# A change to a kernel

A Trainium2 kernel in Tile. Each change is traced through the code before it is run; then its result is given, and at the end why.

## The inputs

From the reference program:

~~~python
D_MODEL = 1024
BATCH = 1
SEQ = 512
DEPTH = 1
DEC_BATCH = 1
DEC_SEQ = 512
PAST_LEN = 128
GRID_W = 64
P_DIM = 256
GLA_HEADS = 4
GLA_DK = 64
GLA_DV = 128
GLA_GATE_RANK = 16
GLA_TAU = 16.0
GLA_CHUNK = 64
ATTN_HEADS = 8
ATTN_KV_HEADS = 2
ATTN_DH = 64
Q_BLOCK = 128
ROPE_THETA = 10000.0
D_FF = 2816
LN_EPS = 1e-5
QK_EPS = 1e-6
GN_EPS = 1e-5
DEEPNORM_ALPHA = (2.0 * DEPTH) ** 0.25
DEEPNORM_BETA = (8.0 * DEPTH) ** -0.25
GLA_QK_W = GLA_HEADS * GLA_DK
GLA_V_W = GLA_HEADS * GLA_DV
ATTN_Q_W = ATTN_HEADS * ATTN_DH
ATTN_KV_W = ATTN_KV_HEADS * ATTN_DH
IN_SPLITS = (GLA_QK_W, GLA_QK_W, GLA_V_W, GLA_V_W, GLA_GATE_RANK, GLA_GATE_RANK, ATTN_Q_W, ATTN_KV_W, ATTN_KV_W)
D_IN = sum(IN_SPLITS)
MIX_W = GLA_V_W + ATTN_Q_W
kernel_name = "hymba_gla_axialrope_gqa_macaron_deepnorm_encoder"
_first_inputs = setup_inputs
_narrow_inputs = setup_inputs
~~~

The reference program's inputs, by name, type and shape:

~~~text
x_prompt: float32 [1, 512, 1024]
x_sample: float32 [1, 512, 1024]
p_prompt: float32 [1, 1, 512, 256]
p_sample: float32 [1, 1, 512, 256]
ffn1_wg: float32 [1, 1024, 2816]
ffn1_wu: float32 [1, 1024, 2816]
ffn1_wd: float32 [1, 2816, 1024]
ln1_g: float32 [1, 1024]
ln1_b: float32 [1, 1024]
w_in: float32 [1, 1024, 2336]
gla_w2f: float32 [1, 16, 256]
gla_b2f: float32 [1, 256]
gla_w2b: float32 [1, 16, 256]
gla_b2b: float32 [1, 256]
gla_gn_g: float32 [1, 128]
q_norm_g: float32 [1, 64]
k_norm_g: float32 [1, 64]
w_out: float32 [1, 1024, 1024]
ln2_g: float32 [1, 1024]
ln2_b: float32 [1, 1024]
ffn2_wg: float32 [1, 1024, 2816]
ffn2_wu: float32 [1, 1024, 2816]
ffn2_wd: float32 [1, 2816, 1024]
ln3_g: float32 [1, 1024]
ln3_b: float32 [1, 1024]
w_pg: float32 [1, 1024, 1024]
b_pg: float32 [1, 1024]
w_pe: float32 [1, 256, 1024]
~~~

## The kernel

This version passes the check below. Parts that the changes do not touch are left out, as marked.

~~~python
from contextlib import ExitStack
import numpy as np
import concourse.bass as bass
import concourse.tile as tile
from concourse import mybir
F32 = mybir.dt.float32
F32R = mybir.dt.float32r
U32 = mybir.dt.uint32
I32 = mybir.dt.int32
AF = mybir.ActivationFunctionType
ALU = mybir.AluOpType
AX = mybir.AxisListType
ALPHA = 2.0 ** 0.25
LN_EPS = 1e-5
QK_EPS = 1e-6
GN_EPS = 1e-5
NT = 4
NKT = 8
PASSES = [(kt, 0, b) for kt in range(NKT) for b in range(2)] + [(kt, 1, 0) for kt in range(NKT)]
NFT = 22
FC = 2
HEADS = 8
GH = 4
PLAN = dict(s0=102,
# ... lines 25 to 28 left out
            A=(157, 159, 160),
# ... lines 30 to 32 left out
NP = NFT // 2
NQ = 2 * NP
LEAD = 2
ORDER = (0, 1, 4, 5, 6, 3, 2)
GROUPS = ((0, 1, 4), (5, 6, 7), (8, 9, 10))
TAIL = (2, 3)
PARTS = ((0, 0), (0, 1), (1, 0))
LOW_UP = (1, 5, 2)
LOW_DOWN = (0, 1, 6, 2)
def up_order():
    two = lambda p, k: [(2 * p, k), (2 * p + 1, k)]
    out = []
    for p in range(LEAD):
        out += two(p, 0) + two(p, 1)
    for p in range(NP):
        more = LEAD <= p + 1 < NP
        out += two(p, 4) + two(p, 5) + (two(p + 1, 0) if more else []) + two(p, 6)
        out += (two(p + 1, 1) if more else []) + two(p, 3) + two(p, 2)
    return out
class Layer:
    def __init__(self, tc, ctx, d, outs):
        self.tc, self.nc, self.d, self.outs = tc, tc.nc, d, outs
        P = lambda name, bufs, **k: ctx.enter_context(tc.tile_pool(name=name, bufs=bufs, **k))
# ... lines 56 to 63 left out
        self.pd = P("pd", 4, space=bass.MemoryType.PSUM)
# ... lines 65 to 69 left out
    def const(self, name, shape, dt=F32):
        t = self.cp.tile(list(shape), dt, name="c_" + name)
        self.nc.sync.dma_start(t, self.d[name])
        return t
    def consts(self, hp):
        nc = self.nc
        C = lambda n, shape, dt=F32: self.cp.tile(list(shape), dt, name="c_" + n)
        def tmp(n, shape):
            t = hp.tile([128, 2, 512], F32R, tag="h", name=n).bitcast(F32).rearrange("p a n -> p (a n)")
            t = t[:, :int(np.prod(shape[1:]))]
            return t.rearrange("p (a b c) -> p a b c", a=4, b=2) if len(shape) == 4 else \
                t.rearrange("p (a b) -> p a b", a=4) if len(shape) == 3 else t
        self.U = self.const("U", (128, 2, 132))
        self.mask = self.const("mask", (128, 2, 128), U32)
# ... lines 84 to 102 left out
    def small(self, n, tag):
        return self.sp.tile([128, n], F32, tag=tag, name=tag)
    def bank_m(self):
        return self.pm.tile([128, 512], F32, tag="pm", name="pm")
    def bank_d(self):
        return self.pd.tile([128, 512], F32, tag="pd", name="pd")
    def split(self, raw, hi, lo, eng=None):
        nc = self.nc
        nc.scalar.activation(hi, raw, AF.Copy)
        (eng or nc.vector).tensor_tensor(lo, raw, hi.bitcast(F32), ALU.subtract)
    def plan(self, srcs):
        self.queue += [src.rearrange("p a n -> p (a n)") if len(src.shape) == 3 else src for src in srcs]
    def raw(self, src):
        self.turn ^= 1
        pool = self.rx if self.rx is not None and self.turn else self.rp
        r = pool.tile([128, 1024], F32, tag="raw", name="raw")
        n = src.shape[1]
        self.nc.sync.dma_start(r[:, :n], src)
        return r[:, :n]
    def piece(self, src, place=None, eng=None):
        w = place() if place else self.wp.tile([128, 2, 512], F32R, tag="w", name="w")
        n = src.shape[1]
        self.split(src, w[:, 0, :n], w[:, 1, :n], eng or self.nc.gpsimd)
        return w
    def prefetch(self):
        while len(self.ready) < 4 and (self.raws or self.queue):
            r = self.raws.pop(0) if self.raws else self.raw(self.queue.pop(0))
            n = r.shape[1] // 2
            self.ready += [self.piece(r[:, :n]), self.piece(r[:, n:])]
        while len(self.raws) < 3 and self.queue:
            self.raws.append(self.raw(self.queue.pop(0)))
    def next_w(self):
        self.prefetch()
        return self.ready.pop(0)
    def expln(self, out, in_, func, **k):
        if self.table is None:
            return self.nc.scalar.activation(out, in_, func, **k)
        with self.tc.issue_after(self.table):
            self.lastx = self.nc.scalar.activation(out, in_, func, **k)
            return self.lastx
    def rsqrt(self, v, n, tag):
        nc = self.nc
        t = self.small(n, tag + "a")
        y = self.small(n, tag + "y")
        self.expln(t, v, AF.Ln)
        self.expln(y, t, AF.Exp, scale=-0.5)
        a = self.small(n, tag + "a")
        nc.vector.scalar_tensor_tensor(a, v, -0.5, y, ALU.mult, ALU.mult)
        nc.vector.tensor_tensor(a, a, y, ALU.mult)
        nc.vector.scalar_tensor_tensor(y, a, 1.5, y, ALU.add, ALU.mult)
        return y
# ... lines 154 to 168 left out
    def x_tiles(self, x3, have=()):
        X = dict(have)
        if not X:
            X["raw"] = self.rest()
        for k in (0, 1, 3):
            if k not in X:
                X[k] = self.xp.tile([128, 4, 2, 512], F32R, tag="x", name=f"X{k}")
        for k in (4, 5, 6):
            X[k] = x3.tile([128, 4, 2, 512], F32R, tag=f"x{k}", name=f"X{k}")
        return X
    def rest(self):
        return self.xp.tile([128, 8, 512], F32, tag="x", name="rest")
    def last_x(self, X, src):
        X[2] = self.xp.tile([128, 4, 2, 512], F32R, tag="x", name="X2")
        for k in range(4):
            self.split(src(k), X[2][:, k, 0], X[2][:, k, 1])
    def load_x(self, X):
        nc = self.nc
        sub = lambda o, x, y: nc.vector.tensor_tensor(o, x, y, ALU.subtract)
        raw = {}
        def get(s, k):
            if s == 0:
                raw[0, k] = self.yp.tile([128, 2, 512], F32, tag="y", name="rawx")
            else:
                raw[1, k] = X["raw"][:, 2 * k:2 * k + 2]
            if (s, k) == (0, 0):
                for a in range(2):
                    nc.sync.dma_start(raw[0, 0][:, a], self.d["xT"][s, :, a])
            else:
                nc.sync.dma_start(raw[s, k], self.d["xT"][s, :, 2 * k:2 * k + 2])
        def put(src, i, c):
            t = X[i][:, 2 * c:2 * c + 2]
            self.split(src, t[:, :, 0], t[:, :, 1])
        def s1(c):
            sub(raw[0, c], raw[0, c], raw[1, c])
            nc.vector.tensor_tensor(raw[1, c], raw[1, c], raw[1, 2 + c], ALU.add)
            put(raw[1, c], 4, c)
        def s2(c):
            sub(raw[1, c], raw[1, 2 + c], raw[0, c])
            put(raw[1, c], 5, c)
        def s4():
            for c in range(2):
                sub(raw[0, 2 + c], raw[0, 2 + c], raw[1, c])
            self.last_x(X, lambda k: raw[0, 2 + k // 2][:, k % 2])
        return dict(get=get, first=lambda k: put(raw[0, k], k // 2, k % 2), s1=s1, s2=s2,
                    s3=lambda c: put(raw[0, c], 6, c), a22=lambda c: put(raw[1, 2 + c], 3, c), s4=s4)
    def w_ops(self, b11, b12, b21, b22, place=None):
        def op(i, src, *pre):
            def f(sums=None, low=None):
                for o, x, y in pre:
                    (sums or self.nc.gpsimd).tensor_tensor(o(), x(), y(), ALU.subtract)
                return self.piece(src(), place, low)
            return i, f
        return dict([op(0, b11), op(1, b21), op(4, b11, (b11, b12, b11)), op(5, b11, (b11, b22, b11)),
                     op(6, b12, (b12, b22, b12)), op(3, b21, (b21, b21, b11)), op(2, b22)])
    def need(self, keys, ahead):
        while self.todo and (any(k not in self.W for k in keys) or len(self.W) < ahead):
            key, f = self.todo.pop(0)
            if key is None:
                f()
            else:
                self.W[key] = f()
    def up_work(self, i, X):
        R, ops = {}, {}
        def load(q, e):
            def f():
                R[q, e] = self.raw(self.d[f"wgu{i}"][2 * (q // 2) + e, q % 2].rearrange("p k f -> p (k f)"))
            return None, f
# ... lines 237 to 240 left out
        def op(q, k):
            first = i == 1 and (q < 2 or (q < 4 and k < 2))
            return ("up", q, k), lambda: ops[q][k](v if first else None, v if first or k in LOW_UP else None)
# ... lines 244 to 271 left out
        def load(p, e):
            def f():
                if p in TAIL:
                    R[p, e] = spare(e)
                    self.nc.sync.dma_start(R[p, e], src(p, e))
                else:
                    R[p, e] = self.raw(src(p, e))
            return None, f
        low = lambda k: self.nc.vector if k in LOW_DOWN else None
        def op(p, k):
            return ("down", p, k), lambda: ops[p][k](None, low(k))
        def op_tail(p, k):
            def f():
                self.D[p, k] = ops[p][k](None, low(k))
            return None, f
# ... lines 287 to 301 left out
    def up(self, i, X, hs, early, side=()):
        nc = self.nc
        A, B, C, U, SG = {}, {}, {}, {}, {}
        add = lambda o, x, y: nc.vector.tensor_tensor(o, x, y, ALU.add)
        def half(n, q):
            if (n, q // 2) not in U:
                U[n, q // 2] = self.yp.tile([128, 2, 512], F32, tag="y", name="u")
            return U[n, q // 2][:, q % 2]
        def use(q, k, src, put=None):
            p, j = divmod(q, 2)
            if (p, k // 2) not in SG:
                SG[p, k // 2] = self.yp.tile([128, 2, 512], F32, tag="y", name="sg")
# ... lines 314 to 343 left out
        for n, (q, k) in enumerate(up_order()):
# ... lines 345 to 352 left out
            elif k == 4:
                C[q] = self.bank_d()
            bank = B[q] if k == 1 else C[q] if k in (4, 2) else A[q]
            for kt in range(4):
                for m, (a, b) in enumerate(PARTS):
                    nc.tensor.matmul(bank, w[:, a, kt * 128:(kt + 1) * 128], X[k][:, kt, b],
                                     start=(k in (0, 1, 4) and kt == 0 and m == 0), stop=(kt == 3 and m == 2),
                                     skip_group_check=k not in (0, 1, 4))
# ... lines 361 to 366 left out
    def h_ops(self, p, k, SG, hs):
# ... lines 368 to 370 left out
        def out(dst, src):
            n = src.shape[1]
            h = self.yp.tile([128, 2, 512], F32R, tag="y", name="hs")[:, :, :n]
            self.split(src, h[:, 0], h[:, 1])
            nc.sync.dma_start(dst, h.bitcast(F32))
        if p in TAIL:
# ... lines 377 to 381 left out
            return
        g, j = next((g, gr.index(p)) for g, gr in enumerate(GROUPS) if p in gr)
        to = lambda i: hs[g, i][:, j]
        if k == 0:
# ... lines 386 to 413 left out
    def big(self):
        self.XB.append(self.xp.tile([128, 4, 2, 512], F32R, tag="x", name="XB"))
        return self.XB[-1]
    def h_load(self, hs, n):
        g, k = divmod(n, 7)
        t = self.XB[n % 4] if n >= 4 else self.big()
        self.nc.sync.dma_start(t[:, 0:3].bitcast(F32), hs[g, ORDER[k]])
    def h_tail(self, hs, s):
        H = {}
        A, B = self.XB[1 - s if s == 0 else 2], self.XB[0 if s == 0 else 3]
        places = [A[:, 0], A[:, 1], A[:, 2], B[:, 0], B[:, 1], B[:, 2],
                  self.XB[1][:, 3] if s == 0 else self.wp.tile([128, 2, 512], F32R, tag="w", name="w")]
        for k, t in zip(ORDER, places):
            H[k] = t.rearrange("p a n -> p (a n)").rearrange("p (g h n) -> p g h n", g=2, h=2)
            self.nc.sync.dma_start(H[k].bitcast(F32), hs["t", s, k])
        return H
    def stat(self, s, t, dd):
        if s not in self.st:
            self.st[s] = self.sp.tile([128, NT, 2, 6], F32, tag="bn", name="bn", bufs=2)
        self.nc.vector.bn_stats(self.st[s][:, t, dd], self.Y[s, t][:, dd * 512:(dd + 1) * 512])
    def down(self, hs, hp, residual, ln):
        nc = self.nc
        GOES = {0: (0, 0), 1: (0, 0), 5: (0, 1), 4: (1, 1), 6: (1, 1), 3: (1, 0), 2: (0, 1)}
        touched, banks = set(), {}
        residual = list(residual)
        def evac(s, t, dd, bank):
            if (s, t) not in self.Y:
                self.Y[s, t] = self.yp.tile([128, 1024], F32, tag="y", name=f"Y{s}{t}")
            yv = self.Y[s, t][:, dd * 512:(dd + 1) * 512]
            if (s, t, dd) in touched:
                nc.vector.tensor_tensor(yv, yv, bank, ALU.add)
            else:
                touched.add((s, t, dd))
                nc.scalar.activation(yv, bank, AF.Copy)
        def product(k, H, D, nt, row, last=False):
            if k in (0, 4, 1):
                banks[k] = [(self.bank_m if k == 0 else self.bank_d)() for _ in range(nt)]
            b = banks[0] if k in (0, 5, 6, 3) else banks[1] if k == 1 else banks[4]
            m, n = GOES[k]
            for t in range(nt):
                for g, (h, d) in enumerate(zip(H, D)):
                    for x, (a, c) in enumerate(PARTS):
                        nc.tensor.matmul(b[t], h[:, a, t * 128:(t + 1) * 128], d[:, c],
                                         start=(k in (0, 4, 1) and g == 0 and x == 0),
                                         stop=(g == len(H) - 1 and x == 2), skip_group_check=k not in (0, 1, 4))
# ... lines 459 to 461 left out
                evac(s, tt, n, b[t])
                if last and k in (1, 6, 3, 2):
                    self.stat(s, tt, n)
                yield
        for n in range(21):
# ... lines 467 to 472 left out
            D = [self.W.pop(x) for x in keys]
            H = [self.XB[n % 4][:, j] for j in range(3)]
# ... lines 475 to 480 left out
        HT = [self.h_tail(hs, s) for s in range(2)]
        self.rx = None
        first = ln(0)
        for s in range(2):
            banks.clear()
            for k in ORDER:
                H = [HT[s][k][:, g] for g in range(2)]
                yield from product(k, H, [self.D[p, k] for p in TAIL], 2, lambda m, t: (s, 2 * m + t), True)
                if s == 1:
                    next(first, None)
            if s == 0:
                self.prefetch()
                next(first)
        for _ in ln(1):
            pass
    def spills(self, i):
        D = self.tc.dram_tile
        hs = {(g, k): D([128, 3, 2, 512], F32, name=f"hs{i}_{g}_{k}") for g in range(3) for k in range(7)}
        hs.update({("t", s, k): D([128, 2, 2, 256], F32, name=f"hs{i}_t{s}_{k}") for s in range(2) for k in range(7)})
        return hs
    def ffn(self, i, ysrc, ln, have=(), mid=None, side=lambda pool: ()):
        P = lambda name, bufs: self.tc.tile_pool(name=f"{name}{i}", bufs=bufs, reuse_waits="tile")
# ... lines 503 to 505 left out
        def place():
            if not tail_places:
                tail_places.extend(["h"] * 11 + ["x2", "x3", "w"])
            x = tail_places.pop(0)
            pool = self.hp if x == "h" else self.wp
            return self.XB[int(x[1])][:, 3] if x[0] == "x" else pool.tile([128, 2, 512], F32R, tag=x, name="dt")
        def spare(e):
            return self.hp.tile([128, 1024], F32, tag="h", name="dr")
        with P("x3", 1) as x3:
            X = self.XO = self.x_tiles(x3, have)
            self.todo = self.up_work(i, X) + self.down_work(i, place, spare)
            yield from self.up(i, X, hs, {1: lambda: [self.h_load(hs, n) for n in range(2)]}, side(x3))
        with P("hp", 13) as hp:
# ... lines 519 to 524 left out
            def res(s, t):
                r = hp.tile([128, 2, 512], F32R, tag="h", name="r").bitcast(F32).rearrange("p a n -> p (a n)")
                self.nc.sync.dma_start(r, ysrc(s, t))
                y = self.Y[s, t]
                self.nc.vector.scalar_tensor_tensor(y, r, 2.0 * ALPHA, y, ALU.mult, ALU.add)
            todo = [(4 if s == 0 else 6, lambda s=s, t=t: res(s, t)) for s in range(2) for t in range(NT)]
            yield from self.down(hs, hp, todo, ln)
    def row(self, i, j, t):
        src = self.d["lnw"][2 * (i - 1) + j:2 * (i - 1) + j + 1, :]
        self.nc.sync.dma_start(t, src.partition_broadcast(128).rearrange("p a n -> p (a n)"))
        return t
    def ln_scale(self, s, eps, fast=False):
        nc = self.nc
        mv = self.sp.tile([128, 2, NT], F32, tag="mv", name="mv", bufs=2)
        for t in range(NT):
            nc.vector.bn_aggr(mv[:, :, t], self.st[s][:, t])
        del self.st[s]
        v = self.small(NT, "lnv")
        nc.vector.tensor_scalar_add(v, mv[:, 1], eps)
        return mv[:, 0], (self.rsqrt if fast else self.rsqrt_dve)(v, NT, "ln")
    def ln_z(self, s, t, m, r):
        y = self.Y[s, t]
        self.nc.vector.tensor_scalar(y, y, m[:, t:t + 1], r[:, t:t + 1], op0=ALU.subtract, op1=ALU.mult)
    def affine(self, z, g, b):
        self.nc.vector.tensor_tensor(z, z, g, ALU.mult)
        self.nc.vector.tensor_tensor(z, z, b, ALU.add)
    def turn_k(self, s, i, k):
        nc = self.nc
        p = self.bank_d()
        for t in range(NT):
            nc.tensor.transpose(p[:, t * 128:(t + 1) * 128], self.Y[s, t][:, k * 128:(k + 1) * 128], self.ident)
        c = 16 * (i - 1) + k
        nc.scalar.activation(p, p, AF.Identity, scale=self.lnT[:, c:c + 1], bias=self.lnT[:, c + 8:c + 9])
        return p
    def flip(self, s, i, name, raw=None):
        nc = self.nc
        self.X[s] = [self.xp.tile([128, 4, 2, 512], F32R, tag="x", name=f"{name}{s}{j}") for j in range(2)]
        for k in range(8):
            p = self.turn_k(s, i, k)
            x = self.X[s][k // 4][:, k % 4]
            nc.scalar.activation(x[:, 0], p, AF.Copy)
            nc.vector.tensor_tensor(x[:, 1], p, x[:, 0].bitcast(F32), ALU.subtract)
            if raw is not None:
                nc.scalar.activation(raw[:, k], p, AF.Copy)
            yield
    def flip_second(self, s, i):
# ... lines 571 to 573 left out
        for k in range(4):
            p21 = self.turn_k(s, i, k)
            p22 = self.turn_k(s, i, k + 4)
            def put(j, src):
                x = X[j][:, k]
                nc.scalar.activation(x[:, 0], src, AF.Copy)
                nc.vector.tensor_tensor(x[:, 1], src, x[:, 0].bitcast(F32), ALU.subtract)
            a11, a12 = X["raw"][:, k], X["raw"][:, 4 + k]
            if k % 2 == 0:
                r = self.yp.tile([128, 2, 512], F32, tag="y", name="r22")
# ... lines 584 to 596 left out
    def tok_group(self, s, nq, width, kt0, evac):
        nc = self.nc
        banks = [self.bank_m() for _ in range(NT)]
        for q in range(nq):
            w = [self.next_w()[:, :, :width] for _ in range(2)]
            for t in range(NT):
                for a in range(2):
                    kt = kt0 + 2 * q + a
                    x = self.X[s][kt // 4][:, kt % 4]
                    for m, (i, j) in enumerate(((0, 0), (0, 1), (1, 0))):
                        nc.tensor.matmul(banks[t][:, :width], x[:, i, t * 128:(t + 1) * 128], w[a][:, j],
                                         start=(q == 0 and a == 0 and m == 0),
                                         stop=(q == nq - 1 and a == 1 and m == 2))
# ... lines 610 to 612 left out
class Middle:
    def __init__(self, L, ctx, h1):
        self.L, self.tc, self.nc, self.d = L, L.tc, L.nc, L.d
        tc = self.tc
        P = lambda name, bufs: ctx.enter_context(tc.tile_pool(name=name, bufs=bufs, reuse_waits="tile"))
# ... lines 618 to 630 left out
    def m8(self, name, shape, dt=F32):
        return self.p8.tile(list(shape), dt, tag="m8", name=name)
    def m2(self, name, dt=F32, shape=(128, 512)):
        return self.p2.tile(list(shape), dt, tag="m2", name=name)
    def ev(self, name):
        return self.ep.tile([128, 512], F32, tag="ev", name=name)
    def put(self, n, s, t, tl):
        self.nc.sync.dma_start(self.spill[n, s][t], tl)
    def g_gr(self, s):
        def evac(t, b):
            g = self.ev("gr")
            self.nc.scalar.activation(g, b, AF.Silu)
            self.put("G", s, t, g)
        return self.L.tok_group(s, 4, 512, 0, evac)
    def preload(self):
        name = "natural_log_exp_and_others"
        self.L.table = self.tc.keep_in_program_order(self.nc.scalar.preload_act_table_set(name)).ins
    def g_gv(self, s):
        def evac(t, b):
            g = self.ev("gv")
            self.nc.scalar.activation(g, b, AF.Copy)
            self.put("gv", s, t, g)
        return self.L.tok_group(s, 4, 512, 0, evac)
    def g_gqk(self, s):
        nc, L = self.nc, self.L
        for u in range(4):
            w = [L.next_w().rearrange("p h (k f) -> p h k f", k=4) for _ in range(2)]
            p = L.bank_m()
            for kt in range(NKT):
                x = L.X[s][kt // 4][:, kt % 4]
                for m, (a, b) in enumerate(((0, 0), (0, 1), (1, 0))):
                    nc.tensor.matmul(p, w[kt // 4][:, a, kt % 4], x[:, b], start=(kt == 0 and m == 0),
                                     stop=(kt == NKT - 1 and m == 2))
                if kt == NKT - 1:
# ... lines 665 to 668 left out
    def rms(self, ss, n, div, eps, tag):
        v = self.L.small(n, tag + "v")
        self.nc.vector.tensor_scalar(v, ss, 1.0 / div, eps, op0=ALU.mult, op1=ALU.add)
        return (self.L.rsqrt if self.L.table is not None else self.L.rsqrt_dve)(v, n, tag)
    def norm_rope(self, x, n, i):
        nc = self.nc
        nt = x.shape[1]
        ss = self.L.small(nt * n, f"ss{i}")
        for t in range(nt):
            sq = self.m2("sq")[:, :n * 64]
            nc.scalar.activation(sq, x[:, t], AF.Square)
            nc.vector.tensor_reduce(ss[:, t * n:(t + 1) * n], sq.rearrange("p (h c) -> p h c", h=n), AX.X, ALU.add)
        r = self.rms(ss, nt * n, 64.0, QK_EPS, f"qk{i}")
        return r
    def rope_tok(self, x, r, n, i, t):
        nc = self.nc
        h3 = lambda a: a.rearrange("p (h c) -> p h c", h=n)
        nc.vector.tensor_tensor(h3(x), h3(x), r.unsqueeze(2).to_broadcast([128, n, 64]), ALU.mult)
        sw = self.m2("sw")[:, :n * 64]
        v = lambda a: a.rearrange("p (h x a c) -> p h x a c", h=n, x=2, a=2)
        tb = self.L.rope[:, i, 1, t].rearrange("p (x a c) -> p x a c", x=2, a=2)
        for a in range(2):
            nc.gpsimd.tensor_tensor(v(sw)[:, :, :, a], v(x)[:, :, :, 1 - a],
                                    tb[:, :, a].unsqueeze(1).to_broadcast([128, n, 2, 16]), ALU.mult)
        nc.vector.tensor_tensor(h3(x), h3(x), self.L.rope[:, i, 0, t].unsqueeze(1).to_broadcast([128, n, 64]), ALU.mult)
        nc.vector.tensor_tensor(x, x, sw, ALU.add)
    def akvz(self, s, out):
        nc, L = self.nc, self.L
        V = self.vp.tile([128, 2, NT, 128], F32R, tag="v", name="V")
        kr = self.kp.tile([128, NT, 128], F32, tag="kr", name="kr")
        zt = self.sp.tile([128, NT, 32], F32, tag="zt", name="zt", bufs=2)
        out += [kr, V, zt]
        def evac(t, b):
            vv = b[:, 128:256].rearrange("p (k c) -> p k c", k=2)
            nc.scalar.activation(kr[:, t], b[:, 0:128], AF.Copy)
            nc.scalar.activation(V[:, :, t, 0:64], vv, AF.Copy)
            nc.scalar.activation(zt[:, t], b[:, 256:288], AF.Copy)
            nc.vector.tensor_tensor(V[:, :, t, 64:128], vv, V[:, :, t, 0:64].bitcast(F32), ALU.subtract)
        yield from L.tok_group(s, 4, 288, 0, evac)
        r = self.norm_rope(kr.rearrange("p a n -> p (a n)").unsqueeze(1), 2 * NT, 1)
        for t in range(NT):
            self.rope_tok(kr[:, t], r[:, 2 * t:2 * t + 2], 2, 1, t)
    def aq(self, s, out):
        qr = [self.L.yp.tile([128, 2, 512], F32, tag="y", name="qr") for _ in range(2)]
        out += qr
        def evac(t, b):
            self.nc.scalar.activation(qr[t // 2][:, t % 2], b, AF.Copy)
            if t % 2:
                r = self.norm_rope(qr[t // 2], HEADS, 0)
                for u in range(2):
                    self.rope_tok(qr[t // 2][:, u], r[:, u * HEADS:(u + 1) * HEADS], HEADS, 0, t - 1 + u)
        return self.L.tok_group(s, 4, 512, 0, evac)
    def decay(self, s, zt):
        nc, L = self.nc, self.L
        p = L.bank_d()
        for t in range(NT):
            nc.tensor.transpose(p[0:32, t * 128:(t + 1) * 128], zt[:, t], L.ident)
        yield
        z = self.sp.tile([128, 512], F32R, tag="zT", name="zT", bufs=1)
# ... lines 728 to 731 left out
        for t in range(NT):
            b = L.bank_d()
            nc.tensor.matmul(b, z[0:98, t * 128:(t + 1) * 128], self.L.w2[0:98], start=True, stop=True)
            e = self.ev("lse")
            nc.scalar.activation(e, b, AF.Abs)
# ... lines 737 to 741 left out
    def qk_stacks(self, s, qr, kr, order):
        nc, L = self.nc, self.L
        t2 = lambda n: L.yp.tile([128, 2, 512], F32R, tag="y", name=n)
        Q, K = {}, {}
        Q[0], Q[1], K[0], Q[2], Q[3], K[1] = [t2(n) for n in ("Q0", "Q1", "K0", "Q2", "Q3", "K1")]
        self.Q[s], self.K[s] = Q, K
        for hp in order:
            p = L.bank_d()
            for t in range(NT):
                src = kr[:, t] if hp is None else qr[t // 2][:, t % 2, hp * 128:(hp + 1) * 128]
                nc.tensor.transpose(p[:, t * 128:(t + 1) * 128], src, L.ident)
            for i in range(2):
                own, oth = slice(64 * i, 64 * i + 64), slice(64 - 64 * i, 128 - 64 * i)
                if hp is None:
                    for r in (own, oth):
                        nc.scalar.activation(K[i][r, 0], p[own], AF.Copy)
# ... lines 758 to 764 left out
    def attn(self, V, free):
        nc, L = self.nc, self.L
        for s in range(2):
            self.mix[s, 1] = L.xp.tile([128, 4, 2, 512], F32R, tag="x", name="mixA")
        units = [(s, h, qp) for s in range(2) for h in range(HEADS) for qp in range(2)]
        P, O, PT, done = {}, {}, {}, []
        def front(f, *a):
            with self.tc.high_priority(200):
                f(*a)
        def scores(u, j):
            s, h, qp = units[u]
            ts = slice((2 * qp + j) * 128, (2 * qp + j + 1) * 128)
            S = L.bank_d()
            for m in range(2):
                nc.tensor.matmul(S, self.Q[s][h // 2][:, h % 2, ts], self.K[s][h // 4][:, m],
                                 start=(m == 0), stop=(m == 1))
            nm = self.sp.tile([128, 1], F32, tag="nm", name="nm", bufs=6)
            nc.vector.tensor_reduce(nm, S, AX.X, ALU.max, negate=True)
            p = self.m2("P")
            sm = self.sp.tile([128, 1], F32, tag="sm", name="sm", bufs=6)
# ... lines 785 to 788 left out
        def flip(u, j):
            S = L.bank_d().rearrange("p (a n) -> p a n", a=NT)
            for kt in range(NT):
                nc.tensor.transpose(S[:, kt], P[u, j][:, kt * 128:(kt + 1) * 128], L.ident)
            if j == 0:
                PT[u] = self.m8("PT", (128, 2, NT, 256), F32R)
            pt = PT[u][:, :, :, j * 128:(j + 1) * 128]
            nc.scalar.activation(pt[:, 0], S, AF.Copy)
            nc.vector.tensor_tensor(pt[:, 1], S, pt[:, 0].bitcast(F32), ALU.subtract)
        def values(u):
            s, h, qp = units[u]
            i, qs = h % 2, slice(qp * 256, qp * 256 + 256)
            if u % 4 == 0:
                O[u // 4] = self.op.tile([128, 512], F32, tag="o", name="o")
            o = O[u // 4]
            b = L.bank_d()[:, :256]
            for kt in range(NT):
                for j in range(2):
                    nc.tensor.matmul(b, V[s][:, h // 4, kt], PT[u][:, j, kt], start=(kt == 0 and j == 0),
                                     stop=(kt == NT - 1 and j == 1))
            own, oth = slice(64 * i, 64 * i + 64), slice(64 - 64 * i, 128 - 64 * i)
            nc.scalar.activation(o[own, qs], b[oth], AF.Copy)
            nc.vector.tensor_tensor(o[own, qs], b[own], o[own, qs], ALU.add)
            if u % 4 == 3:
                done.append((self.mix[s, 1], h // 2, o))
        def finish(u):
            front(values, u)
            while done and free():
                mx, g, o = done.pop(0)
                nc.scalar.activation(mx[:, g, 0], o, AF.Copy)
                nc.vector.tensor_tensor(mx[:, g, 1], o, mx[:, g, 0].bitcast(F32), ALU.subtract)
# ... lines 820 to 834 left out
    def gla(self, s):
        nc, L = self.nc, self.L
        f, bw = slice(0, 64), slice(64, 128)
        T = {}
        def pre(hp):
            if hp == 0:
                T["mx"] = L.xp.tile([128, 4, 2, 512], F32R, tag="x", name="mixG")
                self.mix[s, 0] = T["mx"]
                T["A"] = self.vp.tile([128, 2, NT, 128], F32, tag="v", name="A")
# ... lines 844 to 851 left out
            R = [self.sp.tile([128, 8], F32, tag=f"R{e}", name=f"R{e}", bufs=2) for e in range(2)]
            E = self.m8("E", (128, 2, 2, 512))
# ... lines 854 to 856 left out
            for dr in range(2):
                sc = self.sp.tile([128, 2, 8], F32, tag="sc", name="sc")
                for hf in range(2):
                    b = L.bank_d().rearrange("p (a n) -> p a n", a=2)
                    for a in range(2):
                        nc.tensor.matmul(b[:, a, :132], l[:, dr, 2 * hf + a], self.L.U[:, dr], start=True, stop=True)
                    for j, sg in ((0, 1.0), (1, -1.0)):
                        L.expln(E[:, dr, j, hf * 256:(hf + 1) * 256].rearrange("p (a n) -> p a n", a=2),
                                             b[:, :, :128], AF.Exp, scale=sg)
                    nc.vector.tensor_copy(
# ... lines 867 to 870 left out
                ex = self.sp.tile([128, 7], F32, tag="ex", name="ex")
                if dr == 0:
                    nc.vector.tensor_tensor(ex, sc[:, 1, 0:7], sc[:, 0, 1:8], ALU.add)
                else:
                    nc.vector.tensor_tensor(ex, sc[:, 1, 1:8], sc[:, 0, 0:7], ALU.add)
                for e in range(2):
                    rs, rd = slice(64 * e, 64 * e + 64), slice(64 * dr, 64 * dr + 64)
                    L.expln(R[e][rd, 1 - dr:8 - dr], ex[rs], AF.Exp)
                    for i in range(2):
                        nc.vector.tensor_tensor(z[rd, e, i], qk[rs, i], E[rs, dr, i], ALU.mult)
                yield
        def one(h):
            cs = slice(h * 128, (h + 1) * 128)
            gv = self.m2("gvh", shape=(128, NT, 128))
            G = self.m2("Gh", shape=(128, NT, 128))
            for t in range(NT):
                nc.sync.dma_start(gv[:, t], self.spill["gv", s][t][:, cs])
                nc.sync.dma_start(G[:, t], self.spill["G", s][t][:, cs])
            q1, k1 = T["z", h][:, 0], T["z", h][:, 1]
            R = T["R", h]
            b = L.bank_d()
            for t in range(NT):
                nc.tensor.transpose(b[:, t * 128:(t + 1) * 128], k1[:, t * 128:(t + 1) * 128], L.ident)
            kT = self.m2("kT", shape=(128, NT, 128))
            nc.scalar.activation(kT.rearrange("p a n -> p (a n)"), b, AF.Copy)
            yield
            U = [L.bank_d().rearrange("p (c n) -> p c n", c=4) for _ in range(2)]
            for c in range(8):
                rw = slice(64 * (c % 2), 64 * (c % 2) + 64)
                nc.tensor.matmul(U[c % 2][:, c // 2], kT[rw, c // 2], gv[rw, c // 2], start=True, stop=True)
            if h % 2 == 0:
                T["W"] = self.m8("W", (128, 2, 8, 128))
            W = T["W"][:, h % 2]
            nc.gpsimd.memset(W[f, 0], 0.0)
            nc.gpsimd.memset(W[bw, 7], 0.0)
            up = lambda c, rd: U[c % 2][rd, c // 2]
            nc.scalar.activation(W[f, 1], up(0, f), AF.Copy)
            nc.scalar.activation(W[bw, 6], up(7, bw), AF.Copy)
            for c in range(1, 7):
                nc.vector.scalar_tensor_tensor(W[f, c + 1], W[f, c], R[f, c:c + 1], up(c, f), ALU.mult, ALU.add)
                cb = 7 - c
                nc.vector.scalar_tensor_tensor(W[bw, cb - 1], W[bw, cb], R[bw, cb:cb + 1], up(cb, bw), ALU.mult, ALU.add)
            nc.gpsimd.tensor_tensor(W[f, 1:8], W[f, 1:8], R[f, 1:8].unsqueeze(2).to_broadcast([64, 7, 128]), ALU.mult)
            nc.gpsimd.tensor_tensor(W[bw, 0:7], W[bw, 0:7], R[bw, 0:7].unsqueeze(2).to_broadcast([64, 7, 128]), ALU.mult)
            yield
            A = T["A"][:, h % 2]
            S = [L.bank_d().rearrange("p (a n) -> p a n", a=NT) for _ in range(2)]
            for t in range(NT):
                ts = slice(t * 128, (t + 1) * 128)
                for dr in range(2):
                    rd = slice(64 * dr, 64 * dr + 64)
                    nc.tensor.matmul(S[dr][:, t], k1[rd, ts], q1[rd, ts], start=True, stop=True)
            for dr in range(2):
                nc.vector.copy_predicated(A, self.L.mask[:, dr].unsqueeze(1).to_broadcast([128, NT, 128]), S[dr])
            T["h", h] = gv, G, W, A
            yield
        def two_a(h):
            gv, G, W, A = T["h", h]
            q1 = T["z", h][:, 0]
            o = L.bank_d().rearrange("p (a n) -> p a n", a=4)
            for t in range(NT):
                nc.tensor.matmul(o[:, t], A[:, t], gv[:, t], start=True, stop=False)
                for cc in range(2):
                    c = 2 * t + cc
                    nc.tensor.matmul(o[64 * cc:64 * cc + 64, t], q1[:, c * 64:(c + 1) * 64], W[:, c],
                                     start=False, stop=True)
            sq = self.m2("osq", shape=(128, NT, 128))
            nc.scalar.activation(sq, o, AF.Square)
            ss = L.small(NT, "oss")
            nc.vector.tensor_reduce(ss, sq, AX.X, ALU.add)
            r = self.rms(ss, NT, 128.0, GN_EPS, "gn")
            for t in range(NT):
                nc.vector.scalar_tensor_tensor(G[:, t], o[:, t], r[:, t:t + 1], G[:, t], ALU.mult, ALU.mult)
            yield
        def two_b(h):
            G, mx = T["h", h][1], T["mx"]
            b = L.bank_d()
            for t in range(NT):
                nc.tensor.transpose(b[:, t * 128:(t + 1) * 128], G[:, t], L.ident)
            nc.scalar.activation(mx[:, h, 0], b, AF.Identity, scale=self.L.gn)
            nc.vector.scalar_tensor_tensor(mx[:, h, 1], b, self.L.gn, mx[:, h, 0].bitcast(F32), ALU.mult, ALU.subtract)
            yield
        return pre, one, two_a, two_b
    def wout(self, s, part):
        nc, L = self.nc, self.L
        if part == 1:
            for t in range(NT):
                y = L.yp.tile([128, 1024], F32, tag="y", name=f"h{s}{t}")
                nc.sync.dma_start(y, self.spill["h1", s][t])
                L.Y[s, t] = y
        L.X[s] = [self.mix.get((s, 0)), self.mix.get((s, 1))]
        for dd in range(2):
            def evac(t, b):
                yv = L.Y[s, t][:, dd * 512:(dd + 1) * 512]
                if part == 1:
                    nc.vector.scalar_tensor_tensor(yv, yv, ALPHA, b, ALU.mult, ALU.add)
                else:
                    nc.vector.tensor_tensor(yv, yv, b, ALU.add)
                    L.stat(s, t, dd)
            yield from L.tok_group(s, 2, 512, 4 * part, evac)
class Ticker:
    def __init__(self, gen):
        self.gen, self.n, self.left = gen, 0, True
    def to(self, n):
        while self.left and self.n < n:
            self.left = next(self.gen, self) is not self
            self.n += self.left
    def end(self):
        self.to(1 << 30)
    def place(self, side, at):
        for n in at:
            self.to(n)
            next(side)
        assert next(side, self) is self
    def weave(self, side, pieces, target):
        start = self.n
        for k in range(pieces):
            assert next(side, self) is not self
            self.to(min(target, start + (target - start) * (k + 1) // pieces))
def merge(gen, inserts):
    k = 0
    for _ in gen:
        yield
        k += 1
        while inserts and inserts[0][0] <= k:
            next(inserts.pop(0)[1])
            yield
def build(tc, d, outs):
    nc = tc.nc
    ctx = ExitStack()
    with ctx:
        L = Layer(tc, ctx, d, outs)
# ... lines 1003 to 1012 left out
        def ln_tail(i, rx):
            L.rows = []
            def f(s):
                m, r = L.ln_scale(s, 4 * LN_EPS)
                for t in range(NT):
                    L.ln_z(s, t, m, r)
                    if t == 1:
                        if s == 0 and i == 3:
                            L.rows += [L.row(i, j, rx.tile([128, 1024], F32, tag="raw", name="lnr")) for j in range(2)]
                        yield
                    if i == 1:
                        nc.sync.dma_start(z1[s][t], L.Y[s, t])
                yield
            return f
        def mid(hp):
            L.ident = L.const("ident", (128, 128))
            L.consts(hp)
        with tc.tile_pool(name="rx1", bufs=3, reuse_waits="tile") as L.rx:
# ... lines 1031 to 1033 left out
        with ExitStack() as mctx:
            M = Middle(L, mctx, h1)
            o0, q0, o1, q1 = [], [], [], []
            def projections():
                yield from M.akvz(0, o0)
# ... lines 1039 to 1041 left out
                yield from M.akvz(1, o1)
                yield from M.aq(1, q1)
                yield from M.g_gv(0)
                yield from M.g_gqk(0)
# ... lines 1046 to 1053 left out
            def rows1():
                m = M.m8("h1", (128, 4, 512))
                for c in (slice(0, 512), slice(512, 1024)):
                    for j in range(2):
                        src = d["lnw"][j:j + 1, c]
# ... lines 1059 to 1067 left out
            main.weave(rows1(), 8, 100)
            main.to(PLAN["s0"])
            main.weave(M.qk_stacks(0, q0, o0[0], (None, 0, 1, 2, 3)), 5, PLAN["s1"])
            main.to(130)
            M.preload()
            A, B = M.gla(0), M.gla(1)
            A00 = A[0](0)
            attn = M.attn((o0[1], o1[1]), lambda: main.n > 256)
            sB = M.qk_stacks(1, q1, o1[0], (0, 1, 2, None, 3))
            d0, d1 = M.decay(0, o0[2]), M.decay(1, o1[2])
            ins = sorted([(k, d0) for k in PLAN["d0"]] + [(k, sB) for k in PLAN["sB"]] + [(k, d1) for k in PLAN["d1"]]
                         + [(k, A00) for k in PLAN["A"]], key=lambda x: x[0])
            side = merge(attn, ins)
            p = 0
            for k, n in PLAN["seg"]:
                main.weave(side, k - p, n)
                main.to(n)
                p = k
            assert next(side, None) is None, p
            def order():
                yield from A00
                for _ in range(PLAN["b"][0]):
                    yield
                yield from A[1](0)
                yield from A[1](1)
                yield from A[2](0)
                yield from A[2](1)
                yield from A[0](1)
                yield from A[3](0)
                yield from A[3](1)
                yield from A[1](2)
                yield from A[1](3)
                yield from A[2](2)
                yield from A[2](3)
                yield from B[0](0)
                yield from A[3](2)
                yield from A[3](3)
                yield from B[1](0)
                yield from B[1](1)
                yield from B[2](0)
                yield from B[2](1)
                yield from B[0](1)
                yield from B[3](0)
                yield from B[3](1)
                yield from B[1](2)
                yield from B[1](3)
                yield from B[2](2)
                yield from B[2](3)
                for _ in range(PLAN["b"][1]):
                    yield
                yield from B[3](2)
                yield from B[3](3)
            main.weave(order(), 60 - len(PLAN["A"]) + PLAN["b"][0] + PLAN["b"][1], PLAN["end"])
            main.end()
            def ln2(s, fast):
                m, r = L.ln_scale(s, LN_EPS, fast)
                for t in range(NT):
                    L.ln_z(s, t, m, r)
                    nc.sync.dma_start(z2[s][t], L.Y[s, t])
            ln2(0, True)
            main = Ticker(M.wout(1, 0))
            main.to(14)
            raw = L.rest()
            main.weave(L.flip(0, 2, "h2T", raw), 8, 32)
            main.end()
            ln2(1, False)
        L.table = None
        have = {0: L.X[0][0], 1: L.X[0][1], "raw": raw}
        def rows2(pool):
            m = pool.tile([128, 4, 256], F32, tag="fix", name="fix")
            out = []
            def load(c, s, t):
                for j in range(2):
                    if s == t == 0:
                        src = d["lnw"][2 + j:3 + j, c * 256:c * 256 + 256]
                        nc.sync.dma_start(m[:, j], src.partition_broadcast(128).rearrange("p a n -> p (a n)"))
                    nc.sync.dma_start(m[:, 2 + j], z2[s][t + j][:, c * 256:c * 256 + 256])
            def work(c, s, t):
                L.affine(m[:, 2:4], *[m[:, j].unsqueeze(1).to_broadcast([128, 2, 256]) for j in range(2)])
                for j in range(2):
                    nc.sync.dma_start(h2[s][t + j][:, c * 256:c * 256 + 256], m[:, 2 + j])
# ... lines 1149 to 1158 left out
        L.rx = ctx.enter_context(tc.tile_pool(name="rx2", bufs=3, reuse_waits="tile"))
# ... lines 1160 to 1163 left out
        with ExitStack() as fctx:
            fp = fctx.enter_context(tc.tile_pool(name="fin", bufs=1, reuse_waits="tile"))
            bpg = fp.tile([128, 1024], F32, tag="bpg", name="bpg")
            nc.sync.dma_start(bpg, d["bpg"].partition_broadcast(128).rearrange("p a n -> p (a n)"))
            pT = {}
            for s in range(2):
                pT[s] = fp.tile([128, 2, 2, 512], F32R, tag=f"pT{s}", name=f"pT{s}")
                praw = fp.tile([128, 2, 512], F32, tag="praw", name="praw")
                nc.sync.dma_start(praw, d["pT"][s])
                L.split(praw, pT[s][:, :, 0], pT[s][:, :, 1])
            def finish():
                for s in range(2):
                    for dd in range(2):
                        ds = slice(dd * 512, (dd + 1) * 512)
                        lg = {}
                        yield from L.tok_group(s, 4, 512, 0, lg.__setitem__)
                        w = [L.next_w() for _ in range(2)]
                        for t in range(NT):
                            g = fp.tile([128, 512], F32, tag="g", name="g", bufs=4)
# ... lines 1183 to 1186 left out
                            for c in range(0, 512, n):
                                gc, wc = g[:, c:c + n], [x[:, :, c:c + n] for x in w]
                                oc = slice(dd * 512 + c, dd * 512 + c + n)
                                pe = L.bank_d()[:, :n]
                                for a in range(2):
                                    for m, (i, j) in enumerate(((0, 0), (0, 1), (1, 0))):
                                        nc.tensor.matmul(pe, pT[s][:, a, i, t * 128:(t + 1) * 128], wc[a][:, j],
                                                         start=(a == 0 and m == 0), stop=(a == 1 and m == 2))
                                    yield
# ... lines 1196 to 1202 left out
def constants():
# ... lines 1204 to 1207 left out
    U = np.zeros((128, 2, 132), f)
    same = ch[:, None] == ch[None, :]
# ... lines 1210 to 1218 left out
    m = np.stack([same & (j[:, None] <= j[None, :]), same & (j[:, None] > j[None, :])], 1)
    o["mask"] = m.astype(np.uint32)
    n = np.arange(512)
    inv = f(10000.0) ** (-np.arange(0, 32, 2, dtype=f) / f(32))
    ar = (n // 64).astype(f)[:, None] * inv
    ac = (n % 64).astype(f)[:, None] * inv
    C = np.concatenate([np.cos(ar), np.cos(ar), np.cos(ac), np.cos(ac)], 1)
    S = np.concatenate([-np.sin(ar), np.sin(ar), -np.sin(ac), np.sin(ac)], 1)
# ... lines 1227 to 1272 left out
def kernel(**inputs):
    import concourse.bacc as bacc
    from concourse.bass_utils import run_bass_kernel_spmd
    arrays = layout(inputs)
    nc = bacc.Bacc("TRN2", target_bir_lowering=False, num_devices=1)
    d = {k: nc.dram_tensor("in_" + k, v.shape, mybir.dt.from_np(v.dtype), kind="ExternalInput").ap()
         for k, v in arrays.items()}
    outs = [nc.dram_tensor(f"out_{i}", (512, 1024), F32, kind="ExternalOutput").ap() for i in range(2)]
    with tile.TileContext(nc) as tc:
        build(tc, d, outs)
    r = run_bass_kernel_spmd(nc, [{"in_" + k: v for k, v in arrays.items()}], core_ids=[0])
    return tuple(r.results[0][f"out_{i}"][None] for i in range(2))
~~~

## The check

Each version is built for the chip and then run in the instruction-level simulator with its race detector on. The run must end, and the outputs must be finite and agree with the reference within bounds. A version can fail by a data race, a semaphore race, a deadlock, NaN or inf, wrong values, a read of memory that it has not written, or a refusal by the build. The simulator fills memory that was never written with NaN and refuses most reads of bytes that still belong to an earlier tile. Tile gives a tile its slot at its first write; tiles of one tag take their slots in the order in which the code first writes them, while other ready work may be reordered; a deadlock over slots is found when the kernel is built.

## Change 1, to the kernel above

~~~diff
--- before.py
+++ after.py
@@ -894,6 +894,16 @@
             kT = self.m2("kT", shape=(128, NT, 128))
             nc.scalar.activation(kT.rearrange("p a n -> p (a n)"), b, AF.Copy)
             yield
+            A = T["A"][:, h % 2]
+            S = [L.bank_d().rearrange("p (a n) -> p a n", a=NT) for _ in range(2)]
+            for t in range(NT):
+                ts = slice(t * 128, (t + 1) * 128)
+                for dr in range(2):
+                    rd = slice(64 * dr, 64 * dr + 64)
+                    nc.tensor.matmul(S[dr][:, t], k1[rd, ts], q1[rd, ts], start=True, stop=True)
+            for dr in range(2):
+                nc.vector.copy_predicated(A, self.L.mask[:, dr].unsqueeze(1).to_broadcast([128, NT, 128]), S[dr])
+            yield
             U = [L.bank_d().rearrange("p (c n) -> p c n", c=4) for _ in range(2)]
             for c in range(8):
                 rw = slice(64 * (c % 2), 64 * (c % 2) + 64)
@@ -912,16 +922,6 @@
                 nc.vector.scalar_tensor_tensor(W[bw, cb - 1], W[bw, cb], R[bw, cb:cb + 1], up(cb, bw), ALU.mult, ALU.add)
             nc.gpsimd.tensor_tensor(W[f, 1:8], W[f, 1:8], R[f, 1:8].unsqueeze(2).to_broadcast([64, 7, 128]), ALU.mult)
             nc.gpsimd.tensor_tensor(W[bw, 0:7], W[bw, 0:7], R[bw, 0:7].unsqueeze(2).to_broadcast([64, 7, 128]), ALU.mult)
-            yield
-            A = T["A"][:, h % 2]
-            S = [L.bank_d().rearrange("p (a n) -> p a n", a=NT) for _ in range(2)]
-            for t in range(NT):
-                ts = slice(t * 128, (t + 1) * 128)
-                for dr in range(2):
-                    rd = slice(64 * dr, 64 * dr + 64)
-                    nc.tensor.matmul(S[dr][:, t], k1[rd, ts], q1[rd, ts], start=True, stop=True)
-            for dr in range(2):
-                nc.vector.copy_predicated(A, self.L.mask[:, dr].unsqueeze(1).to_broadcast([128, NT, 128]), S[dr])
             T["h", h] = gv, G, W, A
             yield
         def two_a(h):
@@ -1088,35 +1088,25 @@
                 yield from A00
                 for _ in range(PLAN["b"][0]):
                     yield
-                yield from A[1](0)
-                yield from A[1](1)
-                yield from A[2](0)
-                yield from A[2](1)
-                yield from A[0](1)
-                yield from A[3](0)
-                yield from A[3](1)
-                yield from A[1](2)
-                yield from A[1](3)
-                yield from A[2](2)
-                yield from A[2](3)
-                yield from B[0](0)
-                yield from A[3](2)
-                yield from A[3](3)
-                yield from B[1](0)
-                yield from B[1](1)
-                yield from B[2](0)
-                yield from B[2](1)
-                yield from B[0](1)
-                yield from B[3](0)
-                yield from B[3](1)
-                yield from B[1](2)
-                yield from B[1](3)
-                yield from B[2](2)
-                yield from B[2](3)
-                for _ in range(PLAN["b"][1]):
+                def two(H, p, nxt):
+                    g = [H[1](p), H[1](p + 1)]
+                    for j in (0, 0, 0, 1, 1):
+                        next(g[j])
+                        yield
+                    yield from H[2](p)
+                    next(g[1])
                     yield
-                yield from B[3](2)
-                yield from B[3](3)
+                    yield from H[3](p)
+                    yield from H[2](p + 1)
+                    yield from nxt
+                    for _ in range(PLAN["b"][1] if nxt is last else 0):
+                        yield
+                    yield from H[3](p + 1)
+                last = ()
+                yield from two(A, 0, A[0](1))
+                yield from two(A, 2, B[0](0))
+                yield from two(B, 0, B[0](1))
+                yield from two(B, 2, last)
             main.weave(order(), 60 - len(PLAN["A"]) + PLAN["b"][0] + PLAN["b"][1], PLAN["end"])
             main.end()
             def ln2(s, fast):
~~~

### Trace

1. The diff in order.
 - Hunk 1a: in `one(h)` the score block (`A`, two `S` banks from tag `pd`, eight matmuls, two `copy_predicated`) moves up, after `kT` and before `U`.
 - Hunk 1b: the old copy of that block goes; `T["h", h] = gv, G, W, A` and the final `yield` now follow the gpsimd scaling of `W`.
 - Hunk 2: `order()` is rewritten around `two(H, p, nxt)`, which interleaves two `one` generators with `two_a`, `two_b` and `nxt`. Tags touched through these calls: `m2`, `m8`, `pd`, the `sp` tags, and through `pre` also `x` and `v`.

2. Score block operands. `S[dr][:, t]` is written from `k1[rd, ts]` and `q1[rd, ts]`, views of `T["z", h]`, bound at the top of `one`. `A = T["A"][:, h % 2]` is bound before use. Nothing in the block reads `kT`, `U` or `W`, so its move breaks no data edge. `T["h", h]` is stored after `gv, G, W, A` all have names. The block's operand forms are unchanged: matmul to PSUM, VectorE with a single tensor input from PSUM, mask and A in SBUF.

3. Row tiles. For dr=0 the rows are 0..63 into `S[0]`, for dr=1 rows 64..127 into `S[1]`. The PSUM page of the Trainium skill warns that different row tiles writing one bank at once collide. Here each row half has its own bank; likewise `U[c % 2]` pairs rows `64*(c%2)` with its own bank. The now adjacent pairs S then U come from a four-slot tag: with kT's `b` in slot 0, S takes two more and U0 one; U1 needs one to be released. Bank `b` is released by the `activation` into `kT`, which precedes. That closes the bank count without a hold.

4. Banks across pieces. Can a bank stay held over a switch of generators? `b` is read before the first yield, both `S` banks before the second, both `U` banks before the third. In `two_a`, `o` is allocated and read for the last time by the `scalar_tensor_tensor` loop before its yield; after its matmuls come only ScalarE and VectorE steps on `sq`, `ss`, `r`. So no `pd` tile lives over a yield of these functions, and the interleaving cannot make a bank cycle.

5. First trips of `two(A, 0, A[0](1))`. The list `for j in (0, 0, 0, 1, 1)` gives: head 0 kT; head 0 scores; head 0 U, W and `T["h",0]`; head 1 kT; head 1 scores. Then `H[2](0)` reads `T["h",0]`, present. `next(g[1])` runs head 1's U and W part: `h % 2` is 1, so it uses `T["W"]` made by head 0 two steps earlier and stores `T["h",1]`. Then two_b(0), two_a(1), pre(1), two_b(1). Three advances reach the last yield of each `one`, after which no code stands.

6. `m2` slots. First-write order was gv0, G0, kT0, gv1, G1, kT1, osq0, osq1; it is the same now. The difference: kT1 is still unread when osq0 is written, because U of head 1 comes after two_a(0). Does osq0 then wait on a later instruction? At kT1, gv0, G0, gv1, G1 must be held, five with kT1, in both versions; kT0 is free after head 0's U. At osq0, gv0 has just had its last read, the `o` matmuls, which precede `sq`. So five slots, already required before, still suffice. At osq1, the slot of osq0 or kT1 is free too. The pool's count is not visible, but the need does not rise.

7. `m8` and `W`. W of pair 0 comes before pre(1)'s E, W of pair 2 before B's pre(0): the old order as well. Last reads of W, in two_a of the odd head, precede `nxt` in both. Also `T["z", 1]` and `R` of head 1 are read before pre(1) runs, so tags `R0` and `R1` with two slots see the old order.

8. A halves. Head 1 writes half 1 of `T["A"]` before two_a(0) reads half 0: separate columns. Head 2 rewrites half 0 after two_a(0) in program order, and the dependency tracking orders that WAR. `copy_predicated` leaves the unmasked part as pre left it; the initial fill sits in left-out lines, and its place before every head is kept, since pre(0) still precedes the pairs.

9. Piece count. `weave` runs a fixed number of pieces, so a miscount would assert or drop work. Per pair: 5 + 1 + 1 + 1 + 1 + 1 = 10 plus nxt. The old pair: 3 + 3 + 1 + 1 + 1 + 1 = 10. With 40 from pairs and the rest from four pre calls, 60 implies five yields per pre. The `PLAN["b"][1]` idle yields occur only where `nxt is last`; `last = ()` is assigned before any `two` call, and the generators passed elsewhere are other objects. `yield from ()` is legal. The total agrees and the last piece is two_b(3) of B.

10. Position against `main`. Projections presumably contain reads of the group-0 mix and writes of spills, in left-out lines, so a delayed two_b could let a reader be traced first. Count after the idle yields, five per pre. Old: A[3](2) at piece 29, A[3](3) at 30. New: pair 0 ends at 15; pair 2 has its five at 16..20, two_a(2) 21, U of head 3 22, two_b(2) 23, two_a(3) 24, B[0](0) 25..29, two_b(3) 30. Head 3's finish is at the same piece, head 2's earlier.

11. Reads that could move earlier. Head 1's loads of the gv and G spills start at piece 4 in both; head 2 at 16, head 3 at 19 in both; B's pair at 31 in both. B[0](0) moves from 24..28 to 25..29, so its spill reads come later, not sooner. For B, heads 0 and 1 finish two_b at 38 and 45 against 44 and 45, and their reader `wout(1, 0)` starts after `main.end()`. B's mixG takes its slot at its first write, in two_b(0), at 38 against 44, which could matter if main opens an `x` tile in between, and the one-piece slip of B's `A` if it opens a `v` tile in just that step; no printed line shows one.

12. Forecast. The riskiest new access is osq0 being written while kT1 still waits for its U matmuls; it closes because gv0's last reader, `nc.tensor.matmul(o[:, t], A[:, t], gv[:, t]...)`, precedes `sq`. The piece count and the place of two_b(3) agree with the old schedule. The residue is slot counts in left-out lines. A pass is expected.

Verdict before the run: it passes the check (chance of passing: 88 in 100).

### Result

The version passed the check. It also gave the right result on a Trainium2 chip.

## Why change 1 passed

A near version deadlocked:

~~~text
DeadlockException: Deadlock detected!
Tile E_9034 (needed by I-9040, InstActivation from kernel.py::141) is waiting for a slot of tag 'm8' of pool 'm8' (bufs=3); all of that tag's slots are held by W_8875, lq_9021, qk1_8726.
Tile w_9177 (needed by I-9178, InstActivation from kernel.py::111) is waiting for a slot of tag 'w' (without tag= or offset=, a tile's tag is its name) of pool 'w' (bufs=6); all of that tag's slots are held by w_8804, w_8807, w_8894, w_8897, w_9055, w_9058.
[cut]
~~~

From that version to this one:

~~~diff
--- before.py
+++ after.py
@@ -1098,6 +1098,6 @@
                     yield
                     yield from H[3](p)
+                    yield from H[2](p + 1)
                     yield from nxt
-                    yield from H[2](p + 1)
                     for _ in range(PLAN["b"][1] if nxt is last else 0):
                         yield
~~~

The place most easily broken is tag `m8` around `yield from nxt`. There `pre` first writes a new `E`, while the current pair's `W` (one tile for both heads) is still owed a read by the odd head's `two_a`: `nc.tensor.matmul(o[64 * cc:64 * cc + 64, t], q1[:, c * 64:(c + 1) * 64], W[:, c],`. This version writes `yield from H[2](p + 1)` before `yield from nxt`, so the reads that free `W` precede that `E`.

The near version had those two lines the other way round. Its message says `E_9034` waits for an `m8` slot (bufs=3), with all three held by `W_8875`, `lq_9021` and `qk1_8726`. `W_8875` could go only after a `two_a` traced later. Why that `two_a` could not run ahead is not named. Likely its `o` bank stands behind `pre`'s `pd` banks, whose readers write `E`. The `w` wait looks like a follower, but the message is cut.

The rule comes from the checker's statement and the message: a tag's tiles take slots in code order, and a tile that needs a slot should not precede the last reads that free it, unless those reads are sure to be able to run ahead. The rest of the diff reorders independent work: the score block reads neither `kT`, `U` nor `W`.

The trace in hindsight. The forecast was right, and step 7 decided it: "Last reads of W, in two_a of the odd head, precede `nxt` in both." The near run confirms that this order matters. Steps 5 and 4 slip, without harm to this version. Step 5 says that head 0 made `T["W"]` two steps earlier; it is four pieces, piece 3 against piece 7. Step 4's "the interleaving cannot make a bank cycle" does not follow from what it lists: a bank whose reader waits for another tag's slot stays held, which is likely how `o` was kept back in the near version. Recounted: 10 pieces per pair in both orders, pair 0 ending at 15, two_b(3) of A at 30, and B's first two two_b at 38 and 45 against 44 and 45; five `m2` tiles at kT1 and again at osq0. Step 12 ranked osq0 as the riskiest access; the near run points to `E` after `W` instead, which step 7 had closed. Five yields per pre in step 9 is inferred from the constant 60, and the `m2` slot count and main's position in steps 6, 10 and 11 rest on left-out lines; the pass settles those doubts for the build and the simulator.

To carry over. When generators that share a small slot tag are re-interleaved, check for each new tile of that tag that the last reads of the tiles filling its slots are written earlier; here `two_a` of the odd head must precede the next `pre`.
